# A change to a kernel

A Trainium2 kernel in raw Bass. Each change is traced through the code before it is run; then its result is given, and at the end why.

## The inputs

From the reference program:

~~~python
D_MODEL = 1024
BATCH = 1
SEQ = 256
DEPTH = 1
MEM_LEN = 256
EPS = 1e-6
S5_WIDTH = 512
S5_GROUP = 16
S5_GROUPS = S5_WIDTH // S5_GROUP
S5_STATE = 64
SGU_WIDTH = 1024
SGU_HEADS = 8
SGU_HEAD_DIM = SGU_WIDTH // SGU_HEADS
CHUNK = 128
XATTN_HEADS = 4
XATTN_HEAD_DIM = D_MODEL // XATTN_HEADS
D_FF = ((8 * D_MODEL // 3 + 255) // 256) * 256
OFF_U = S5_WIDTH
OFF_V = OFF_U + SGU_WIDTH
OFF_GA = OFF_V + SGU_WIDTH
OFF_GB = OFF_GA + D_MODEL
IN_COLS = OFF_GB + D_MODEL
DEPTH_2 = 2
HEAD_DIM = 64
NA_HEADS = 8
NA_WIDTH = NA_HEADS * HEAD_DIM
GRID_W = 64
NA_KH_MAX = 8
NA_KW = 16
NA_QCOLS = 16
NA_KCOLS = NA_QCOLS + NA_KW
SW_HEADS = 8
SW_KV_HEADS = 2
SW_GROUP = SW_HEADS // SW_KV_HEADS
SW_WIDTH = SW_HEADS * HEAD_DIM
SW_KV_WIDTH = SW_KV_HEADS * HEAD_DIM
SW_WINDOW = 128
SW_BLOCK = 128
ROT_DIM = HEAD_DIM // 4
ROPE_THETA = 500000.0
OFF_QNA = NA_WIDTH
OFF_KNA = 2 * NA_WIDTH
OFF_VNA = 3 * NA_WIDTH
OFF_QSW = OFF_VNA + SW_WIDTH
OFF_KSW = OFF_QSW + SW_KV_WIDTH
def setup_inputs(seed=0):
    out = dict(first_inputs(seed))
    for name, value in second_inputs(seed + 1).items():
        if name != "x":
            out[name + "_2"] = value
    return out
def setup_inputs(seed=0):
    import zlib
    import numpy as np
    out = dict(_drawn_inputs(seed))
    spreads = {}
    factors = {'mix_norm_g': 4.813,
     's5_lam_re': 64.0,
     's5_lam_im': 25.248,
     's5_log_step': 28.939,
     's5_b_re': 40.496,
     's5_b_im': 40.928,
     's5_c_re': 40.96,
     's5_c_im': 40.208,
     'sgu_ln_g': 8.0,
     'sgu_ln_b': 8.0,
     'sgu_bias': 7.67,
     'xattn_norm_g': 8.0,
     'mem_norm_g': 8.0,
     'ffn_norm_g': 4.039,
     'final_norm_g': 2.759,
     'emb_ln_g_2': 2.87,
     'emb_ln_b_2': 2.811,
     'b_gate_2': 8.0,
     'na_rpb_2': 8.0,
     'sw_sink_2': 8.0,
     'w_branch_na_2': 3.361,
     'w_branch_sw_2': 4.879,
     'w_out_2': 2.759}
    for name, (base, spread) in spreads.items():
        noise = np.random.default_rng([zlib.crc32(name.encode()), seed]).standard_normal(out[name].shape)
        drawn = base * np.exp(spread * noise) if base else spread * noise
        out[name] = __import__('jax').numpy.asarray(drawn.astype(out[name].dtype))
    for name, factor in factors.items():
        out[name] = (out[name] * factor).astype(out[name].dtype)
    return out
~~~

## The kernel

This version passes the check below. Parts that the changes do not touch are left out, as marked.

~~~python
from contextlib import ExitStack
import numpy as np
import concourse.bass as bass
from concourse import mybir
P = 128
TOK = 256
TB = TOK // P
D = 1024
KD = D // P
SLOTS = 7
CHUNK_F = 2048
BANKS = 8
# ... lines 13 to 15 left out
F32 = mybir.dt.float32
F32R = mybir.dt.float32r
I32 = mybir.dt.int32
AX_X = mybir.AxisListType.X
# ... lines 20 to 25 stand in the diff
MOE_CHUNKS = 3 * MOE_PER
CAP = P
OVER = (2 * TOK) // (CAP + 1)
PASSES = MOE_E + OVER + 1
# ... lines 30 to 51 left out
    chunks, after = [], {}
# ... lines 53 to 61 left out
def plan_chunks():
# ... lines 63 to 71 left out
        c += [("k8", f"w_out_{layer}", i) for i in range(4)]
        if layer == 0:
            c += ffn_chunks("dense", FF_STEPS)
    for e in range(MOE_E):
        c += moe_chunks(e)
    return c
def plan_units():
    u = []
    def add(name, n):
        u.extend((name, i) for i in range(n))
    add("t_x", 4)
# ... lines 83 to 90 stand in the diff
    add("k", 4)
    add("v", 4)
    add("sgu", 4)
    add("pb", 4)
# ... lines 95 to 128 left out
CHUNK_AT = {c: n for n, c in enumerate(CHUNKS)}
UNITS = plan_units()
UNIT_AT = {u: n for n, u in enumerate(UNITS)}
MOE_C0 = CHUNK_AT[("k8", "moe_gate", 0)]
assert len(CHUNKS) % SLOTS == 0 and MOE_C0 % SLOTS == 0 and MOE_CHUNKS % SLOTS == 0 and len(CHUNK_AT) == len(CHUNKS) and len(UNIT_AT) == len(UNITS)
def build(nc, a, out, stop=None):
    with ExitStack() as ctx:
        def sb(name, shape, dt=F32):
            return ctx.enter_context(nc.sbuf_tensor(name, shape, dt))
# ... lines 138 to 141 left out
        ident = sb("ident", [P, P])
        gains = sb("gains", [P, 4, KD])
        s5d = sb("s5d", [P, 4])
# ... lines 145 to 147 left out
        mv = sb("mv", [P, TB, 2])
        ve = sb("ve", [P, TB])
        sd = sb("sd", [P, TB])
        rstd = sb("rstd", [P, TB])
# ... lines 152 to 157 stand in the diff
        rsum = sb("rsum", [P, 2, TB])
        esink = sb("esink", [P, 2, TB])
        rt = sb("rt", [P, 12, TB, 8])
        mask = rt[:, 11, :, :]
# ... lines 162 to 166 left out
        psum = ctx.enter_context(nc.psum_tensor("psum", [P, BANKS, BF], F32))
        with ExitStack() as early:
            def region(name, shape, dt=F32):
                return early.enter_context(nc.sbuf_tensor(name, shape, dt))
            big = region("big", [P, 16384])
            xT = region("xT", [P, KD, TOK])
            memT = region("memT", [P, KD, TOK])
            r_zu = region("r_zu", [P, 2048])
            r_zv = region("r_zv", [P, 2048])
            r_ga = region("r_ga", [P, 2048])
            r_gb = region("r_gb", [P, 2048])
            r_k = region("r_k", [P, 2048])
            r_v = region("r_v", [P, 2048])
            uT = region("uT", [P, 4, TOK])
# ... lines 181 to 194 left out
        e_h = sb("e_h", [P, 2, 256])
        eT_h = sb("eT_h", [P, 2, 2, P], F32R)
        eT_l = sb("eT_l", [P, 2, 2, P], F32R)
        def view(region, lo, size, pat, **kw):
# ... lines 199 to 214 stand in the diff
        gbT = view(r_gb, 0, 2048, "p (k t) -> p k t", t=TOK)
        kT = view(r_k, 0, 2048, "p (k t) -> p k t", t=TOK)
        v_t = view(r_v, 0, 2048, "p (b d) -> p b d", b=TB)
        ygT = memT[:, 0:4, :]
        yaT = memT[:, 4:8, :]
        sbias = yaT.rearrange("p a t -> p (a t)")
        prob = view(r_zv, 0, 1024, "p (n b m) -> p n b m", n=2, b=TB)
        probT = view(r_zv, 1024, 1024, "p (n b l) -> p n b l", n=2, b=TB)
        logit = uT[:, :, :].rearrange("p a t -> p (a t)").rearrange("p (n b m) -> p n b m", n=2, b=TB)
        qT = zuT
        oT = xT
        silu = view(r_zu, 0, 1024, "p (n m) -> p n m", n=2)
        hT = view(r_zu, 1024, 1024, "p (n j t) -> p n j t", n=2, j=2)
        nabias = [view(big, 4096 * m, 4096, "p (h b m) -> p h b m", h=8, b=TB) for m in range(2)]
        bc = view(big, 8192, 7168, "p (n d) -> p n d", d=D)
        swmask = big[:, 15360:15872].rearrange("p (b m) -> p b m", b=TB)
        rope = big[:, 15872:15904].rearrange("p (b c f) -> p b c f", b=TB, c=2)
        wr = big[:, 15904:15968].rearrange("p (k e) -> p k e", e=8)
        before = big[:, 15968:16096]
        iota = big[:, 16096:16224]
        qk_t = view(r_gb, 0, 1536, "p (b d) -> p b d", b=TB)
        rtmp = view(r_zv, 0, 2048, "p (n b m) -> p n b m", n=8, b=TB)
        qnT = view(r_zu, 0, 1024, "p (k t) -> p k t", t=TOK)
        knT = view(r_zu, 1024, 1024, "p (k t) -> p k t", t=TOK)
        v_na = view(r_v, 0, 1024, "p (b d) -> p b d", b=TB)
        onT = view(r_v, 1024, 1024, "p (k t) -> p k t", t=TOK)
        qsT = view(r_k, 0, 1024, "p (k t) -> p k t", t=TOK)
        ksT = r_k[:, 1024:1280]
        v_sw = view(r_k, 1280, 256, "p (b d) -> p b d", b=TB)
        osT = view(memT[:, :, :].rearrange("p a t -> p (a t)"), 0, 1024, "p (k t) -> p k t", t=TOK)
# ... lines 245 to 248 left out
        loads = {n: sem("ld_" + n) for n in (
            "x", "mem", "ident", "gains", "prm", "b", "lnv", "sgu", "sbias", "s5d", "cw", "bgate", "sink",
            "nab", "bc0", "bcn", "consts")}
        dve_step = sem("dve_step")
        scan_step = sem("scan_step")
# ... lines 254 to 262 left out
        cneg_ready = sem("cneg_ready")
# ... lines 264 to 302 left out
        def bank(u):
            return psum[:, UNIT_AT[u] % BANKS, :]
        def open_unit(pe, u):
            n = UNIT_AT[u]
            if n >= BANKS:
                pe.wait_ge(bank_free[n % BANKS], n // BANKS)
        def close_unit(last, u):
            last.then_inc(bank_full[UNIT_AT[u] % BANKS], 1)
        def take_unit(eng, u):
            n = UNIT_AT[u]
            eng.wait_ge(bank_full[n % BANKS], n // BANKS + 1)
        def free_unit(last, u):
            last.then_inc(bank_free[UNIT_AT[u] % BANKS], 1)
        def evacuated(eng, u):
            n = UNIT_AT[u]
            eng.wait_ge(bank_free[n % BANKS], n // BANKS + 1)
        def halves(ap):
            return ap.rearrange("p (b c) -> p b c", b=2)
# ... lines 321 to 360 left out
        def _(pool):
            for q in range(4):
                take_unit(pool, ("y", q))
            for m in range(2):
                pool.dma_start(nabias[m], a["na_bias"][m]).then_inc(loads["nab"], 16)
            for n in range(7):
                pool.dma_start(bc[:, n, :], a["bc"][n:n + 1, :].to_broadcast([P, D])).then_inc(loads["bc0"], 16)
            pool.dma_start(swmask, a["sw_mask"]).then_inc(loads["consts"], 16)
            pool.dma_start(rope, a["rope"]).then_inc(loads["consts"], 16)
            pool.dma_start(wr, a["router"]).then_inc(loads["consts"], 16)
            pool.dma_start(before, a["before"]).then_inc(loads["consts"], 16)
            pool.dma_start(iota, a["iota"]).then_inc(loads["consts"], 16)
            for n in range(4):
                pool.wait_ge(xn_ready, 5 + n // 2)
                pool.dma_start(bc[:, 3 + n, :], a["bc"][7 + n:8 + n, :].to_broadcast([P, D])
                               ).then_inc(loads["bcn"], 16)
        @block.tensor
        def _(pe):
# ... lines 379 to 429 left out
            def attention(name, heads, kd, q_of, k_of, v_of, o_rows, dblocks):
                g0 = head0[name]
                for i in range(heads + 2):
# ... lines 433 to 452 left out
                    if 0 <= i - 2 < heads:
# ... lines 454 to 457 left out
                        r0, rn = o_rows(i - 2)
# ... lines 459 to 467 left out
            def product_gu(b, w, full):
                for j in range(2):
                    for k in range(KD):
                        last = nc.tensor.matmul(psum[:, b, j * TOK:(j + 1) * TOK], w[:, k, j * P:(j + 1) * P],
                                                xT[:, k, :], start=(k == 0), stop=(k == KD - 1))
# ... lines 473 to 503 left out
            pe.wait_ge(loads["ident"], 16)
# ... lines 505 to 508 left out
            evacuated(pe, ("t_x", 3))
            for i in range(2):
                form_a(("xa", i), ("k8", "w_in", i), xT)
# ... lines 512 to 534 stand in the diff
                form_a(("ga", i), ("k8", "w_in", 10 + i), xT)
            for i in range(4):
                form_a(("gb", i), ("k8", "w_in", 14 + i), xT)
            evacuated(pe, ("t_mem", 3))
# ... lines 539 to 543 left out
            pe.wait_ge(loads["sgu"], 16)
            pe.wait_ge(loads["sbias"], 16)
            pe.wait_ge(ones_ready, 1)
            for u in range(4):
                open_unit(pe, ("sgu", u))
                for j in range(2):
                    hd = 2 * u + j
                    for b in range(TB):
                        o = bank(("sgu", u))[:, j * TOK + b * P:j * TOK + (b + 1) * P]
                        nc.tensor.matmul(o, zv[:, b, hd * P:(hd + 1) * P], sguT[:, hd, :], start=True, stop=False)
                        last = nc.tensor.matmul(o, ones[0:1, :], sbias[0:1, hd * P:(hd + 1) * P],
                                                start=False, stop=True)
                close_unit(last, ("sgu", u))
            evacuated(pe, ("sgu", 3))
# ... lines 558 to 574 stand in the diff
            pe.wait_ge(ya_ready, 2)
            for c in range(2):
                form_a4("pa", ("k4", "w_proj_a", c), yaT, 2 * c)
            pe.wait_ge(m_ready, 4)
# ... lines 579 to 582 left out
            evacuated(pe, ("t_xattn", 3))
            for i in range(4):
                form_a(("q", i), ("k8", "w_q", i), xT)
            evacuated(pe, ("q", 3))
            evacuated(pe, ("v", 3))
            attention("x", 4, 2, lambda i, k: qT[:, 2 * i + k, :], lambda i, k: kT[:, 2 * i + k, :],
                      lambda i, j, m: v_t[:, m, (2 * i + j) * P:(2 * i + j + 1) * P], lambda i: (0, P), 2)
            evacuated(pe, ("x_o", 3))
# ... lines 591 to 594 left out
            evacuated(pe, ("t_ffn", 3))
            ffn("ffn", FF_STEPS, UNIT_AT[("t_in0", 0)])
            for m in range(2):
# ... lines 598 to 600 left out
                evacuated(pe, (f"t_in{m}", 3))
                for i in range(5):
                    form_b((f"projb{m}", i), ("k8", f"w_in_{m}", i), xT)
                for i in range(4):
                    form_a((f"qk{m}", i), ("k8", f"w_in_{m}", 5 + i), xT)
                for i in range(4):
                    form_a((f"ga{m}", i), ("k8", f"w_in_{m}", 9 + i), xT)
                pe.wait_ge(qk_roped, m + 1)
                for u in range(3):
                    open_unit(pe, (f"t_sw{m}", u))
# ... lines 611 to 643 left out
            pe.wait_ge(loads["consts"], 80)
# ... lines 645 to 747 left out
        def _(act):
            def load(dst, src, name):
                act.dma_start(dst, src).then_inc(loads[name], 16)
            load(h[:, :, :], a["x"].rearrange("a (b p) d -> p (a b) d", p=P), "x")
            load(x_mem, a["mem"].rearrange("a (b p) d -> p (a b) d", p=P), "mem")
            load(ident[:, :], a["ident"], "ident")
            load(gains[:, :, :], a["gains"], "gains")
            load(pt[:, 0:3, :], a["s5_prm"], "prm")
# ... lines 756 to 761 stand in the diff
            stds = [0]
            def std():
                stds[0] += 1
                act.wait_ge(var_ready, stds[0])
                nc.scalar.activation(sd[:, :], ve[:, :], ACT.Sqrt).then_inc(std_ready, 1)
            def copy_T(u0, dst, gain=None):
                for u in range(4):
                    take_unit(act, (u0, u))
                    for j in range(2):
                        src = bank((u0, u))[:, j * TOK:(j + 1) * TOK]
                        k = 2 * u + j
                        if gain is None:
                            last = nc.scalar.activation(dst[:, k, :], src, ACT.Copy)
                        else:
                            last = nc.scalar.activation(dst[:, k, :], src, ACT.Identity,
                                                        scale=gains[:, gain, k:k + 1])
                    free_unit(last, (u0, u))
            def out_of(u, dst, func):
                take_unit(act, u)
                free_unit(nc.scalar.activation(dst, halves(bank(u)), func), u)
            def attention(name, heads, direct, dst_of, rows_of, dblocks, sink_of=None):
                g0 = head0[name]
                for i in range(heads + 2):
# ... lines 785 to 796 left out
                    if 0 <= i - 1 < heads:
                        u, g = (name + "_t", i - 1), g0 + i - 1
                        take_unit(act, u)
                        last = nc.scalar.activation(probT[:, g % 2, :, :], halves(bank(u)), ACT.Copy)
                        free_unit(last, u)
                    if 0 <= i - 2 < heads:
                        u = (name + "_o", i - 2)
                        take_unit(act, u)
                        r0, rn = rows_of(i - 2)
                        src = bank(u)[r0:r0 + rn, 0:dblocks * TOK]
                        last = nc.scalar.activation(dst_of(i - 2), src if dblocks == 1 else halves(src), ACT.Copy)
                        free_unit(last, u)
# ... lines 809 to 816 left out
            act.wait_ge(loads["gains"], 16)
            copy_T("t_x", xT, 0)
            std()
            copy_T("t_mem", memT, 1)
            for i in range(2):
                out_of(("xa", i), uT[:, 2 * i:2 * i + 2, :], ACT.Copy)
            act.wait_ge(prm_exp, 1)
            nc.scalar.activation(pt[:, 20, :], pt[:, 12, :], ACT.Sin)
            nc.scalar.activation(pt[:, 21, :], pt[:, 12, :], ACT.Sin, scale=0.5).then_inc(sin_ready, 1)
# ... lines 826 to 848 stand in the diff
            for i in range(4):
                out_of(("v", i), v_t[:, :, i * 256:(i + 1) * 256], ACT.Copy)
            act.dma_start(sbias[0:1, :], a["sgu_bias"]).then_inc(loads["sbias"], 16)
            for q in range(4):
                evacuated(act, ("y", q))
                nc.scalar.activation(ygT[:, q, :], ygT[:, q, :], ACT.Gelu_apprx_tanh).then_inc(yg_ready, 1)
            for i in range(2):
                take_unit(act, ("glu", i))
                last = nc.scalar.activation(yaT[:, 2 * i:2 * i + 2, :], halves(bank(("glu", i))), ACT.Sigmoid)
                free_unit(last, ("glu", i))
            std()
            copy_T("t_xattn", xT, 2)
            for i in range(4):
                out_of(("q", i), qT[:, 2 * i:2 * i + 2, :], ACT.Copy)
            attention("x", 4, True, lambda i: oT[:, 2 * i:2 * i + 2, :], lambda i: (0, P), 2)
            std()
            copy_T("t_ffn", xT, 3)
# ... lines 866 to 868 left out
            act.wait_ge(loads["bgate"], 16)
            for m in range(2):
                copy_T(f"t_in{m}", xT)
                for i in range(2):
                    out_of((f"projb{m}", i), v_na[:, :, i * 256:(i + 1) * 256], ACT.Copy)
                for i in range(2):
                    out_of((f"projb{m}", 2 + i), qk_t[:, :, i * 256:(i + 1) * 256], ACT.Copy)
                u = (f"projb{m}", 4)
                take_unit(act, u)
                nc.scalar.activation(qk_t[:, :, 512:640], halves(bank(u))[:, :, 0:128], ACT.Copy)
                last = nc.scalar.activation(v_sw, halves(bank(u))[:, :, 128:256], ACT.Copy)
                free_unit(last, u)
                for i in range(2):
                    out_of((f"qk{m}", i), qnT[:, 2 * i:2 * i + 2, :], ACT.Copy)
                for i in range(2):
                    out_of((f"qk{m}", 2 + i), knT[:, 2 * i:2 * i + 2, :], ACT.Copy)
                def gates(name, dst, col0):
                    for i in range(4):
                        take_unit(act, (name, i))
# ... lines 888 to 913 left out
            def move_xe(n):
                act.wait_ge(gathered, n)
                nc.scalar.activation(xe_h[:, :, :].rearrange("p (b k) m -> p b (k m)", b=2), psum[:, 6:8, :],
                                     ACT.Copy).then_inc(xe_high, 1)
            def move_pickT(n):
                act.wait_ge(pickT_full, n)
                nc.scalar.activation(pickT[:, :, :], halves(psum[:, 3, 0:TOK]), ACT.Copy).then_inc(pickT_ready, 1)
            def high_part(p, n):
                act.wait_ge(slot_full[n % SLOTS], p * (16 * MOE_CHUNKS // SLOTS)
                            + 16 * (MOE_C0 // SLOTS + n // SLOTS + 1))
                nc.scalar.activation(w_h[:, n % SPLITS, :], ring[:, n % SLOTS, :], ACT.Copy).then_inc(w_high, 1)
# ... lines 925 to 932 left out
            with act.Fori(0, n_pass) as p:
                for n in range(-1, len(chunks)):
                    if n >= 0:
                        for what, s in after.get(n, []):
# ... lines 937 to 940 left out
                            else:
                                act.wait_ge(hT_full, p * MOE_PER + (s + 1))
                                nc.scalar.activation(eT_h[:, s % 2, :, :],
                                                     halves(psum[:, 2, 256 * (s % 2):256 * (s % 2) + 256]),
                                                     ACT.Copy).then_inc(hT_high, 1)
# ... lines 946 to 951 left out
                nc.scalar.activation(o_h[:, :, :], psum[:, 4:6, :], ACT.Copy).then_inc(oe_high, 1)
# ... lines 953 to 959 left out
        def _(dve):
            V = nc.vector
            steps = [0]
            def link(ins):
                steps[0] += 1
                ins.then_inc(dve_step, 1)
                dve.wait_ge(dve_step, steps[0])
            norms = [0]
            def stats(src, rms, eps):
# ... lines 969 to 976 left out
                if rms:
                    link(V.tensor_tensor(msq[:, :], mv[:, :, 0], mv[:, :, 0], ALU.mult))
                    link(V.tensor_tensor(msq[:, :], msq[:, :], mv[:, :, 1], ALU.add))
                    V.tensor_scalar(ve[:, :], msq[:, :], eps, None, ALU.add).then_inc(var_ready, 1)
# ... lines 981 to 1064 left out
            dve.wait_ge(loads["x"], 16)
            stats(h, True, EPS)
            scaled(xn, h, xn_ready)
            dve.wait_ge(loads["mem"], 16)
            stats(x_mem, True, EPS)
            scaled(n_mem, x_mem, memn_ready)
            row = lambda n: pt[:, n, :]
            LR, LI, LS, STEP, X, KF, R, H, KI, ER = range(10)
            ANG, KA, MAG, NR, ARE, AIM, CRE, CIM, T1, T2 = 12, 10, 11, 13, 14, 15, 16, 17, 18, 19
            SN, SH = 20, 21
            magic = 1.5 * 2.0 ** 23
            def exp_of(dst, src):
                link(V.tensor_scalar(row(X), row(src), -87.0, 88.0, ALU.max, ALU.min))
                link(V.tensor_scalar(row(KF), row(X), 1.4426950408889634, magic, ALU.mult, ALU.add))
                link(V.tensor_scalar(row(KF), row(KF), magic, None, ALU.subtract))
                link(V.scalar_tensor_tensor(row(R), row(KF), -0.693359375, row(X), ALU.mult, ALU.add))
                link(V.scalar_tensor_tensor(row(R), row(KF), 2.12194440e-4, row(R), ALU.mult, ALU.add))
                link(V.tensor_scalar(row(H), row(R), 1.0 / 5040, None, ALU.mult))
                for c in (1.0 / 720, 1.0 / 120, 1.0 / 24, 1.0 / 6, 0.5, 1.0):
                    link(V.scalar_tensor_tensor(row(H), row(H), c, row(R), ALU.add, ALU.mult))
                link(V.tensor_scalar(row(KI).bitcast(I32), row(KF), 127.0, 2.0 ** 23, ALU.add, ALU.mult))
                link(V.scalar_tensor_tensor(row(dst), row(H), 1.0, row(KI), ALU.add, ALU.mult))
            dve.wait_ge(loads["prm"], 16)
            exp_of(STEP, LS)
            link(V.tensor_tensor(row(MAG), row(LR), row(STEP), ALU.mult))
            exp_of(ER, MAG)
            link(V.tensor_tensor(row(ANG), row(LI), row(STEP), ALU.mult))
            link(V.tensor_scalar(row(KA), row(ANG), 1.0 / (2 * np.pi), magic, ALU.mult, ALU.add))
            link(V.tensor_scalar(row(KA), row(KA), magic, None, ALU.subtract))
            c1 = 6.28125
            c2 = float(np.float32(np.floor((2 * np.pi - c1) * 2 ** 21) / 2 ** 21))
            c3 = float(2 * np.pi - c1 - c2)
# ... lines 1097 to 1112 stand in the diff
            link(V.tensor_tensor(row(MAG), row(T1), row(T2), ALU.add))
            link(V.reciprocal(row(MAG), row(MAG)))
            V.tensor_tensor(row(T1), row(NR), row(LR), ALU.mult)
            V.tensor_tensor(row(T2), row(AIM), row(LI), ALU.mult)
            V.tensor_tensor(row(CRE), row(AIM), row(LR), ALU.mult)
            link(V.tensor_tensor(row(CIM), row(NR), row(LI), ALU.mult))
            V.tensor_tensor(row(T1), row(T1), row(T2), ALU.add)
            link(V.tensor_tensor(row(CIM), row(CRE), row(CIM), ALU.subtract))
            V.tensor_tensor(row(CRE), row(T1), row(MAG), ALU.mult)
            link(V.tensor_tensor(row(CIM), row(CIM), row(MAG), ALU.mult))
# ... lines 1123 to 1136 stand in the diff
            for b in range(TB):
                last = V.tensor_scalar(zv[:, b, :], zv[:, b, :], mv[:, b, 0:1], rstd[:, b:b + 1],
                                       ALU.subtract, ALU.mult)
            link(last)
            for b in range(TB):
                last = V.tensor_tensor(zv[:, b, :], zv[:, b, :], ln_v[:, 0, :], ALU.mult)
            link(last)
# ... lines 1144 to 1174 stand in the diff
                zs = zuT[:, 2 * u:2 * u + 2, :]
                last = V.tensor_tensor(zs, zs, halves(bank(("sgu", u))), ALU.mult)
                free_unit(last, ("sgu", u))
            evacuated(dve, ("gb", 3))
            for i in range(4):
                take_unit(dve, ("pb", i))
                gs = gbT[:, 2 * i:2 * i + 2, :]
                last = V.tensor_tensor(gs, gs, halves(bank(("pb", i))), ALU.mult)
                free_unit(last, ("pb", i))
# ... lines 1184 to 1191 stand in the diff
                ys = yaT[:, 2 * i:2 * i + 2, :]
                V.tensor_tensor(ys, ys, ygT[:, 2 * i:2 * i + 2, :], ALU.mult).then_inc(ya_ready, 1)
            def merge(name, first):
                for i in range(4):
                    take_unit(dve, (name, i))
                    gs = gaT[:, 2 * i:2 * i + 2, :]
                    last = V.tensor_tensor(gs, gs, halves(bank((name, i))), ALU.mult)
                    free_unit(last, (name, i))
                    evacuated(dve, (name, i))
# ... lines 1201 to 1204 left out
            evacuated(dve, ("out", 3))
# ... lines 1206 to 1210 left out
            evacuated(dve, ("xo", 3))
# ... lines 1212 to 1215 left out
            dve.wait_ge(loads["bc0"], 16 * 7)
# ... lines 1217 to 1223 left out
            dve.wait_ge(loads["nab"], 32)
            dve.wait_ge(loads["consts"], 80)
            dve.wait_ge(loads["sink"], 16)
            for m in range(2):
                evacuated(dve, (f"projb{m}", 4))
# ... lines 1229 to 1261 left out
                if m == 1:
                    dve.wait_ge(loads["bcn"], 16 * 4)
# ... lines 1264 to 1287 left out
            V.tensor_tensor(rt[:, 7, :, 0:1], v2, v1, ALU.subtract).then_inc(rexp_in, 1)
# ... lines 1289 to 1329 left out
            def move_xe(n):
                dve.wait_ge(xe_high, n)
                V.tensor_tensor(xe_l[:, :, :].rearrange("p (b k) m -> p b (k m)", b=2), psum[:, 6:8, :],
                                xe_h[:, :, :].rearrange("p (b k) m -> p b (k m)", b=2).bitcast(F32),
                                ALU.subtract).then_inc(xe_split, 1)
            V.tensor_copy(h_h[:, :, :], h[:, :, :]).then_inc(h_high, 1)
            dve.wait_ge(h_high, 1)
            V.tensor_tensor(h_l[:, :, :], h[:, :, :], h_h[:, :, :].bitcast(F32), ALU.subtract).then_inc(h_split, 1)
            def low_part(p, n):
                dve.wait_ge(w_high, p * MOE_CHUNKS + (n + 1))
                V.tensor_tensor(w_l[:, n % SPLITS, :], ring[:, n % SLOTS, :], w_h[:, n % SPLITS, :].bitcast(F32),
                                ALU.subtract).then_inc(w_split, 1)
# ... lines 1342 to 1353 left out
            with dve.Fori(0, n_pass) as p:
                for n in range(-1, len(chunks)):
                    for what, s in after.get(n, []):
# ... lines 1357 to 1364 left out
                        else:
                            dve.wait_ge(hT_high, p * MOE_PER + (s + 1))
                            V.tensor_tensor(eT_l[:, s % 2, :, :],
                                            halves(psum[:, 2, 256 * (s % 2):256 * (s % 2) + 256]),
                                            eT_h[:, s % 2, :, :].bitcast(F32), ALU.subtract).then_inc(hT_moved, 1)
# ... lines 1370 to 1374 left out
                V.tensor_tensor(o_l[:, :, :], psum[:, 4:6, :], o_h[:, :, :].bitcast(F32),
                                ALU.subtract).then_inc(oe_split, 1)
# ... lines 1377 to 1382 left out
            dve.wait_ge(loads["bcn"], 16 * 4)
            dve.wait_ge(y_added, n_pass * 4 + 4)
            layer_norm(ysum, bc[:, 5, :], bc[:, 6, :], LN_EPS).then_inc(out_ready, 1)
def weight_stream(w):
    out = np.empty((len(CHUNKS), P, CHUNK_F), np.float32)
    for n, (kind, name, i) in enumerate(CHUNKS):
        m = w[name]
        if m.ndim == 3:
            per = MOE_PER
# ... lines 1392 to 1409 left out
def layout(i):
    f = {k: np.asarray(v) for k, v in i.items()}
    per = pair_heads()
# ... lines 1413 to 1428 left out
    def states(v):
# ... lines 1430 to 1432 left out
    s5_c = np.zeros((P, 2, BLK, 2, S5_C), np.float32)
# ... lines 1434 to 1477 left out
~~~

## The check

Each version is built for the chip and then run in the instruction-level simulator with its race detector on. The run must end, and the outputs must be finite and agree with the reference within bounds. A version can fail by a data race, a semaphore race, a deadlock, NaN or inf, wrong values, a read of memory that it has not written, or a refusal by the build. The simulator fills memory that was never written with NaN and refuses most reads of bytes that still belong to an earlier tile.

## Change 1, to the kernel above

~~~diff
--- before.py
+++ after.py
@@ -20,6 +20,8 @@
 S5_G, S5_P, S5_C = 32, 64, 16
 PAIRS = S5_G // 2
 BLK = 2 * PAIRS
+SPAN = 2
+SCAN = TOK // SPAN
 FF_STEPS = 2816 // 256
 MOE_E = 8
 MOE_PER = 3584 // 256
@@ -83,8 +85,9 @@
     add("t_mem", 4)
     add("xa", 2)
     add("zv", 4)
-    add("t_b", 4)
-    add("bu", BLK)
+    add("t_b", 8)
+    add("bu", BLK // 2)
+    add("kmat", 1)
     add("zu", 4)
     add("ga", 4)
     add("gb", 4)
@@ -152,6 +155,7 @@
         msq = sb("msq", [P, TB])
         lam_a = sb("lam_a", [P, 2, 2, BLK])
         scan_t = sb("scan_t", [P, 3, 2, BLK])
+        kmat = sb("kmat", [P, 2, 4, 32])
         mx = sb("mx", [P, 2, TB])
         negm = sb("negm", [P, 2, TB])
         ssum = sb("ssum", [P, 2, TB])
@@ -199,16 +203,18 @@
             return region[:, lo:lo + size].rearrange(pat, **kw)
         x_mem = view(big, 0, 2048, "p (b d) -> p b d", b=TB)
         n_mem = view(big, 2048, 2048, "p (b d) -> p b d", b=TB)
-        states = big[:, :].rearrange("p (t r k) -> p t r k", r=2, k=BLK)
+        states = view(big, 0, SCAN * 2 * BLK, "p (t r k) -> p t r k", r=2, k=BLK)
         xn = view(r_gb, 0, 2048, "p (b d) -> p b d", b=TB)
         ln_v = view(r_k, 0, 2048, "p (a d) -> p a d", a=2)
         b_raw = view(r_zu, 0, 1024, "p (r k c) -> p r k c", r=2, k=BLK)
         pt = view(r_zu, 1024, 1024, "p (n k) -> p n k", k=BLK)
         b_tmp = view(r_v, 0, 1024, "p (r k c) -> p r k c", r=2, k=BLK)
-        b_wide = view(r_ga, 0, 2048, "p (r k g c) -> p r k g c", r=2, k=BLK, g=2)
-        b_wide_f = r_ga
-        bT = view(r_v, 0, 2048, "p (n m) -> p n m", m=P)
-        cw = xT[:, :, :].rearrange("p a t -> p (a t)").rearrange("p (r k m) -> p r k m", r=2, k=BLK)
+        b_wide_f = [r_ga[:, :], big[:, 8192:10240]]
+        b_wide = [w.rearrange("p (r k g c) -> p r k g c", r=2, k=BLK, g=2) for w in b_wide_f]
+        bT = [w.rearrange("p (n m) -> p n m", m=P) for w in (r_v[:, :], big[:, 10240:12288])]
+        cw = view(big, 12288, 2048, "p (r k m) -> p r k m", r=2, k=BLK)
+        cw_lam = view(big, 14336, 2048, "p (r k m) -> p r k m", r=2, k=BLK)
+        c_tmp = view(r_zu, 0, 1024, "p (k m) -> p k m", k=BLK)
         zuT = view(r_zu, 0, 2048, "p (k t) -> p k t", t=TOK)
         zv = view(r_zv, 0, 2048, "p (b d) -> p b d", b=TB)
         gaT = view(r_ga, 0, 2048, "p (k t) -> p k t", t=TOK)
@@ -512,23 +518,39 @@
             for i in range(4):
                 form_b(("zv", i), ("k8", "w_in", 2 + i), xT)
             pe.wait_ge(bwide_ready, 1)
-            for u in range(4):
+            for u in range(8):
                 open_unit(pe, ("t_b", u))
                 for j in range(4):
+                    n = 4 * (u % 4) + j
                     last = nc.tensor.transpose(bank(("t_b", u))[:, j * P:(j + 1) * P],
-                                               b_wide_f[:, (4 * u + j) * P:(4 * u + j + 1) * P], ident[:, :])
+                                               b_wide_f[u // 4][:, n * P:(n + 1) * P], ident[:, :])
                 close_unit(last, ("t_b", u))
-            evacuated(pe, ("t_b", 3))
+            evacuated(pe, ("t_b", 7))
             evacuated(pe, ("xa", 1))
-            for blk in range(BLK):
-                pair = blk % PAIRS
-                r0 = 32 * (pair % 4)
-                open_unit(pe, ("bu", blk))
-                for r in range(2):
-                    last = nc.tensor.matmul(bank(("bu", blk))[:, r * TOK:(r + 1) * TOK],
-                                            bT[r0:r0 + 32, r * 8 + blk // 4, :],
-                                            uT[r0:r0 + 32, pair // 4, :], start=True, stop=True)
-                close_unit(last, ("bu", blk))
+            for u in range(BLK // 2):
+                open_unit(pe, ("bu", u))
+                for j in range(2):
+                    blk = 2 * u + j
+                    pair = blk % PAIRS
+                    r0 = 32 * (pair % 4)
+                    ch = uT[r0:r0 + 32, pair // 4, :]
+                    earlier, later = (ch[:, 0::2], ch[:, 1::2]) if blk < PAIRS else (ch[:, ::-2], ch[:, 254::-2])
+                    for r in range(2):
+                        o = bank(("bu", u))[:, (2 * j + r) * SCAN:(2 * j + r + 1) * SCAN]
+                        nc.tensor.matmul(o, bT[1][r0:r0 + 32, r * 8 + blk // 4, :], earlier, start=True, stop=False)
+                        last = nc.tensor.matmul(o, bT[0][r0:r0 + 32, r * 8 + blk // 4, :], later,
+                                                start=False, stop=True)
+                close_unit(last, ("bu", u))
+            pe.wait_ge(cneg_ready, 1)
+            open_unit(pe, ("kmat", 0))
+            for d in range(2):
+                for pair in range(PAIRS):
+                    i, q = pair % 4, pair // 4
+                    for r in range(2):
+                        last = nc.tensor.matmul(bank(("kmat", 0))[32 * i:32 * i + 32, (4 * d + q) * 32:(4 * d + q + 1) * 32],
+                                                b_wide[0][:, r, d * PAIRS + pair, :, :].rearrange("p g c -> p (g c)"),
+                                                cw[:, r, d * PAIRS + pair, :], start=(r == 0), stop=(r == 1))
+            close_unit(last, ("kmat", 0))
             for i in range(4):
                 form_a(("zu", i), ("k8", "w_in", 6 + i), xT)
             for i in range(4):
@@ -558,17 +580,24 @@
             for i in range(4):
                 form_a(("pb", i), ("k8", "w_proj_b", i), zuT)
             pe.wait_ge(scan_done, 1)
-            pe.wait_ge(cneg_ready, 1)
+            evacuated(pe, ("kmat", 0))
             for q in range(4):
                 open_unit(pe, ("y", q))
                 for i in range(4):
-                    pair = 4 * q + i
-                    for n in range(4):
-                        d, r = n // 2, n % 2
-                        blk = d * PAIRS + pair
-                        rhs = states[:, :, r, blk] if d == 0 else states[:, ::-1, r, blk]
-                        last = nc.tensor.matmul(bank(("y", q))[32 * i:32 * i + 32, 0:TOK],
-                                                cw[:, r, blk, :], rhs, start=(n == 0), stop=(n == 3))
+                    fwd, bwd = 4 * q + i, PAIRS + 4 * q + i
+                    rows = slice(32 * i, 32 * i + 32)
+                    for odd in range(2):
+                        o = bank(("y", q))[rows, odd * SCAN:(odd + 1) * SCAN]
+                        nc.tensor.matmul(o, kmat[rows, odd, q, :], uT[rows, q, odd::2], start=True, stop=False)
+                        for r in range(2):
+                            if odd:
+                                nc.tensor.matmul(o, cw[:, r, fwd, :], states[:, :, r, fwd], start=False, stop=False)
+                                last = nc.tensor.matmul(o[:, 0:SCAN - 1], cw_lam[:, r, bwd, :],
+                                                        states[:, SCAN - 2::-1, r, bwd], start=False, stop=(r == 1))
+                            else:
+                                nc.tensor.matmul(o, cw[:, r, bwd, :], states[:, ::-1, r, bwd], start=False, stop=False)
+                                last = nc.tensor.matmul(o[:, 1:SCAN], cw_lam[:, r, fwd, :],
+                                                        states[:, 0:SCAN - 1, r, fwd], start=False, stop=(r == 1))
                 close_unit(last, ("y", q))
             pe.wait_ge(yg_ready, 4)
             form_a4("glu", ("k4", "s5_w_glu", 0), ygT, 0)
@@ -756,6 +785,7 @@
             load(b_raw, a["s5_b"], "b")
             load(ln_v, a["sgu_ln"].rearrange("(o a) d -> o a d", o=1).to_broadcast([P, 2, D]), "lnv")
             load(sguT[:, :, :], a["sgu_w"], "sgu")
+            load(cw, a["s5_c"], "cw")
             load(s5d[:, :], a["s5_d"], "s5d")
             load(bgate[:, :, :], a["b_gate"], "bgate")
             load(sink[:, :, :], a["sink"].rearrange("(o a) d -> o a d", o=1).to_broadcast([P, 2, 8]), "sink")
@@ -826,23 +856,27 @@
             for i in range(4):
                 out_of(("zv", i), zv[:, :, i * 256:(i + 1) * 256], ACT.Gelu_apprx_tanh)
             std()
-            for u in range(4):
+            for u in range(8):
                 take_unit(act, ("t_b", u))
-                last = nc.scalar.activation(bT[:, 4 * u:4 * u + 4, :],
+                n = 4 * (u % 4)
+                last = nc.scalar.activation(bT[u // 4][:, n:n + 4, :],
                                             bank(("t_b", u)).rearrange("p (n m) -> p n m", m=P), ACT.Copy)
                 free_unit(last, ("t_b", u))
-            for blk in range(0, BLK, 2):
-                take_unit(act, ("bu", blk))
-                dst = states[:, :, :, blk] if blk < PAIRS else states[:, ::-1, :, blk]
-                last = nc.scalar.activation(dst.rearrange("p t r -> p r t"), halves(bank(("bu", blk))), ACT.Copy)
-                free_unit(last, ("bu", blk))
+            for u in range(0, BLK // 2, 2):
+                take_unit(act, ("bu", u))
+                last = nc.scalar.activation(states[:, :, :, 2 * u:2 * u + 2].rearrange("p t r k -> p k r t"),
+                                            bank(("bu", u)).rearrange("p (k r t) -> p k r t", k=2, r=2), ACT.Copy)
+                free_unit(last, ("bu", u))
+            take_unit(act, ("kmat", 0))
+            last = nc.scalar.activation(kmat[:, :, :, :].rearrange("p d q m -> p (d q m)"),
+                                        bank(("kmat", 0))[:, 0:256], ACT.Copy)
+            free_unit(last, ("kmat", 0))
             for i in range(4):
                 out_of(("zu", i), zuT[:, 2 * i:2 * i + 2, :], ACT.Gelu_apprx_tanh)
             for i in range(4):
                 out_of(("ga", i), gaT[:, 2 * i:2 * i + 2, :], ACT.Sigmoid)
             for i in range(4):
                 out_of(("gb", i), gbT[:, 2 * i:2 * i + 2, :], ACT.Sigmoid)
-            act.dma_start(cw, a["s5_c"]).then_inc(loads["cw"], 16)
             act.wait_ge(zvn_ready, 1)
             for i in range(4):
                 out_of(("k", i), kT[:, 2 * i:2 * i + 2, :], ACT.Copy)
@@ -1097,16 +1131,20 @@
             for c in (c1, c2, c3):
                 link(V.scalar_tensor_tensor(row(ANG), row(KA), -c, row(ANG), ALU.mult, ALU.add))
             V.tensor_scalar(row(ANG), row(ANG), -3.1415925, 3.1415925, ALU.max, ALU.min).then_inc(prm_exp, 1)
-            link(V.memset(b_wide_f[:, :], 0.0))
+            for w in b_wide_f:
+                last = V.memset(w, 0.0)
+            link(last)
             dve.wait_ge(sin_ready, 1)
             link(V.tensor_tensor(row(SH), row(SH), row(SH), ALU.mult))
             link(V.tensor_scalar(row(SH), row(SH), -2.0, 1.0, ALU.mult, ALU.add))
             V.tensor_tensor(row(ARE), row(ER), row(SH), ALU.mult)
             link(V.tensor_tensor(row(AIM), row(ER), row(SN), ALU.mult))
+            V.tensor_tensor(row(T1), row(ARE), row(ARE), ALU.mult)
+            link(V.tensor_tensor(row(T2), row(AIM), row(AIM), ALU.mult))
             for r in range(2):
-                V.tensor_copy(lam_a[:, 0, r, :], row(ARE))
-            V.tensor_scalar(lam_a[:, 1, 1, :], row(AIM), -1.0, None, ALU.mult)
-            V.tensor_copy(lam_a[:, 1, 0, :], row(AIM))
+                V.tensor_tensor(lam_a[:, 0, r, :], row(T1), row(T2), ALU.subtract)
+            V.scalar_tensor_tensor(lam_a[:, 1, 0, :], row(ARE), 2.0, row(AIM), ALU.mult, ALU.mult)
+            V.scalar_tensor_tensor(lam_a[:, 1, 1, :], row(ARE), -2.0, row(AIM), ALU.mult, ALU.mult)
             link(V.tensor_scalar(row(NR), row(ARE), -1.0, None, ALU.add))
             V.tensor_tensor(row(T1), row(LR), row(LR), ALU.mult)
             link(V.tensor_tensor(row(T2), row(LI), row(LI), ALU.mult))
@@ -1123,14 +1161,31 @@
             dve.wait_ge(loads["b"], 16)
             cre = row(CRE).unsqueeze(2).to_broadcast([P, BLK, S5_C])
             cim = row(CIM).unsqueeze(2).to_broadcast([P, BLK, S5_C])
-            for out_r, (r0, r1, op) in enumerate(((0, 1, ALU.subtract), (1, 0, ALU.add))):
-                V.tensor_tensor(b_tmp[:, 0], b_raw[:, r0], cre, ALU.mult)
-                link(V.tensor_tensor(b_tmp[:, 1], b_raw[:, r1], cim, ALU.mult))
-                for g in range(2):
-                    rows = slice(64 * g, 64 * g + 64)
-                    last = V.tensor_tensor(b_wide[rows, out_r, :, g, :], b_tmp[rows, 0], b_tmp[rows, 1], op)
-                link(last)
+            for n in range(2):
+                for out_r, (r0, r1, op) in enumerate(((0, 1, ALU.subtract), (1, 0, ALU.add))):
+                    V.tensor_tensor(b_tmp[:, 0], b_raw[:, r0], cre, ALU.mult)
+                    link(V.tensor_tensor(b_tmp[:, 1], b_raw[:, r1], cim, ALU.mult))
+                    for g in range(2):
+                        rows = slice(64 * g, 64 * g + 64)
+                        last = V.tensor_tensor(b_wide[n][rows, out_r, :, g, :], b_tmp[rows, 0], b_tmp[rows, 1], op)
+                    link(last)
+                if n == 0:
+                    V.tensor_tensor(row(T1), row(CRE), row(ARE), ALU.mult)
+                    V.tensor_tensor(row(T2), row(CIM), row(AIM), ALU.mult)
+                    V.tensor_tensor(row(MAG), row(CRE), row(AIM), ALU.mult)
+                    link(V.tensor_tensor(row(CIM), row(CIM), row(ARE), ALU.mult))
+                    V.tensor_tensor(row(CRE), row(T1), row(T2), ALU.subtract)
+                    link(V.tensor_tensor(row(CIM), row(CIM), row(MAG), ALU.add))
             V.memset(msq[:, :], 0.0).then_inc(bwide_ready, 1)
+            dve.wait_ge(loads["cw"], 16)
+            link(V.tensor_scalar(cw[:, 1], cw[:, 1], -1.0, None, ALU.mult))
+            lam_re = row(ARE).unsqueeze(2).to_broadcast([P, BLK, 32])
+            lam_im = row(AIM).unsqueeze(2).to_broadcast([P, BLK, 32])
+            for r, (one, other, op) in enumerate(((0, 1, ALU.add), (1, 0, ALU.subtract))):
+                V.tensor_tensor(cw_lam[:, r], cw[:, one], lam_re, ALU.mult)
+                link(V.tensor_tensor(c_tmp, cw[:, other], lam_im, ALU.mult))
+                link(V.tensor_tensor(cw_lam[:, r], cw_lam[:, r], c_tmp, op))
+            V.memset(msq[:, :], 0.0).then_inc(cneg_ready, 1)
             evacuated(dve, ("zv", 3))
             stats(zv, False, EPS)
             dve.wait_ge(loads["lnv"], 16)
@@ -1144,31 +1199,32 @@
             for b in range(TB):
                 last = V.tensor_tensor(zv[:, b, :], zv[:, b, :], ln_v[:, 1, :], ALU.add)
             last.then_inc(zvn_ready, 1)
-            for blk in range(1, BLK, 2):
-                take_unit(dve, ("bu", blk))
-                dst = states[:, :, :, blk] if blk < PAIRS else states[:, ::-1, :, blk]
-                last = V.tensor_copy(dst.rearrange("p t r -> p r t"), halves(bank(("bu", blk))))
-                free_unit(last, ("bu", blk))
-            evacuated(dve, ("bu", BLK - 1))
-            evacuated(dve, ("bu", BLK - 2))
-            per = 5
-            ops = 4
-            with dve.Fori(0, (TOK - 1) // per) as t:
+            for u in range(1, BLK // 2, 2):
+                take_unit(dve, ("bu", u))
+                last = V.tensor_copy(states[:, :, :, 2 * u:2 * u + 2].rearrange("p t r k -> p k r t"),
+                                     bank(("bu", u)).rearrange("p (k r t) -> p k r t", k=2, r=2))
+                free_unit(last, ("bu", u))
+            evacuated(dve, ("bu", BLK // 2 - 1))
+            evacuated(dve, ("bu", BLK // 2 - 2))
+            ops = 3
+            def scan_at(prev, cur, done):
+                V.tensor_tensor(scan_t[:, 0:2, :, :], prev.to_broadcast([P, 2, 2, BLK]), lam_a[:, :, :, :],
+                                ALU.mult).then_inc(scan_step, 1)
+                dve.wait_ge(scan_step, done + 1)
+                V.tensor_tensor(scan_t[:, 2], scan_t[:, 0], scan_t[:, 1, ::-1, :], ALU.add).then_inc(scan_step, 1)
+                dve.wait_ge(scan_step, done + 2)
+                cur = cur.rearrange("p a r k -> p (a r) k")
+                V.tensor_tensor(cur, scan_t[:, 2], cur, ALU.add).then_inc(scan_step, 1)
+                dve.wait_ge(scan_step, done + 3)
+            per = 6
+            turns = (SCAN - 1) // per
+            with dve.Fori(0, turns) as t:
                 for j in range(per):
-                    def at(o):
-                        return states[:, bass.ds(t * per + (j + o), 1), :, :].rearrange("p a r k -> p (a r) k")
-                    prev, cur = at(0), at(1)
-                    done = t * (ops * per) + ops * j
-                    V.tensor_tensor(scan_t[:, 0], prev, lam_a[:, 0], ALU.mult).then_inc(scan_step, 1)
-                    V.tensor_tensor(scan_t[:, 1, ::-1, :], prev, lam_a[:, 1], ALU.mult).then_inc(scan_step, 1)
-                    dve.wait_ge(scan_step, done + 1)
-                    V.tensor_tensor(scan_t[:, 2], scan_t[:, 0], cur, ALU.add).then_inc(scan_step, 1)
-                    dve.wait_ge(scan_step, done + 3)
-                    V.tensor_tensor(cur, scan_t[:, 2], scan_t[:, 1], ALU.add).then_inc(scan_step, 1)
-                    dve.wait_ge(scan_step, done + 4)
+                    scan_at(states[:, bass.ds(t * per + j, 1), :, :], states[:, bass.ds(t * per + (j + 1), 1), :, :],
+                            t * (ops * per) + ops * j)
+            for m in range(turns * per + 1, SCAN):
+                scan_at(states[:, m - 1:m, :, :], states[:, m:m + 1, :, :], ops * (m - 1))
             V.memset(msq[:, :], 0.0).then_inc(scan_done, 1)
-            dve.wait_ge(loads["cw"], 16)
-            V.tensor_scalar(cw[:, 1], cw[:, 1], -1.0, None, ALU.mult).then_inc(cneg_ready, 1)
             evacuated(dve, ("zu", 3))
             for u in range(4):
                 take_unit(dve, ("sgu", u))
@@ -1184,8 +1240,10 @@
             dve.wait_ge(loads["s5d"], 16)
             for q in range(4):
                 take_unit(dve, ("y", q))
-                last = V.scalar_tensor_tensor(ygT[:, q, :], uT[:, q, :], s5d[:, q:q + 1],
-                                              bank(("y", q))[:, 0:TOK], ALU.mult, ALU.add)
+                last = V.scalar_tensor_tensor(ygT[:, q, :].rearrange("p (j e) -> p j e", e=2),
+                                              uT[:, q, :].rearrange("p (j e) -> p j e", e=2), s5d[:, q:q + 1],
+                                              bank(("y", q))[:, 0:TOK].rearrange("p (e j) -> p j e", e=2),
+                                              ALU.mult, ALU.add)
                 free_unit(last, ("y", q))
             for i in range(2):
                 evacuated(dve, ("glu", i))
~~~

### Trace

**Step 1. The diff, in order.**
- Constants: SPAN 2, SCAN 128.
- Units: `t_b` 4→8, `bu` 32→16, new `kmat`, 11 fewer in all, so later banks shift.
- New SBUF tensor `kmat`, 1 KiB per partition.
- Views: `states` becomes big[0:8192], second `b_wide` [8192:10240], second `bT` [10240:12288], `cw` [12288:14336], `cw_lam` [14336:16384], `c_tmp` in `r_zu`.
- PE: eight transposes units, paired `bu`, `kmat`, new `y`.
- ACT: `cw` loaded at the start, new evacuations, old DMA removed.
- DVE: squared lambda, two B products, `cw_lam`, `cneg_ready` moved early, shorter scan, interleaved `y` read.

**Step 2. Units and banks.** With the plan order, t_b = 14..21, bu = 22..37, kmat = 38, zu = 39..42, ga = 43..46, gb = 47..50. PE opens them in that order. bu 0 (n=22, bank 6) waits `bank_free[6] >= 2`, met by units 6 and 14. bu 8 (n=30, bank 6) waits 3, met by bu 0. bu 15 is n=37, bank 5. kmat (bank 6) waits 4, met by bu 8. ACT frees even bu and DVE odd bu. Since 22+u keeps parity, each bank's consecutive bu units are freed by one engine, and each reopening waits for the previous free. The wait counts are unambiguous here. Hidden lines 95 to 128 finish the plan; whether the fixed MoE banks depend on the unit count cannot be read.

**Step 3. Can the early `cneg_ready` wait deadlock?** DVE reaches it after `bwide_ready` and `loads["cw"]`, which needs only ACT's initial DMA. DVE then waits for zv, freed by ACT before `t_b`. ACT's `std()` needs DVE `stats(zv)`, also after `cneg_ready`. PE waits for it only after issuing bu. PE's bu 9 needs bu 1 freed by DVE, which comes after zvn; DVE does not wait for kmat on that path. No cycle.

**Step 4. Algebra, forward.** With x the state, x[2m+1] = λ²x[2m-1] + λB u[2m] + B u[2m+1]. `bT[1]` takes `earlier`, `bT[0]` takes `later`. Forward columns 0,2,..,254 and 1,3,..,255 match. Backward, `::-2` gives 255,253,..,1 and `254::-2` gives 254,..,0: 128 each, reversed time. λB: CRE·ARE−CIM·AIM and CIM·ARE+CRE·AIM match. CIM is rewritten right after T2 reads it, with no wait. Is that a write over an unfinished read? VectorE is strict FIFO, and the Trainium skill's VectorE page warns only about read-after-write there, adding that an unheld next op may start earlier. The two ops stream the same row in ascending order, and one intervening op (MAG) separates them; neither is a wait or a drain. The values MAG, T1 and T2 are read only after the link.

**Step 5. Scan.** `lam_a[:,0]` = are²−aim². `lam_a[:,1,0]` = 2·are·aim, `lam_a[:,1,1]` its negative. The reversed add gives real = re·p_re − im·p_im, imaginary = re·p_im + im·p_re. Broadcast [P,1,2,32] to [P,2,2,32] matches the output. turns = 127//6 = 21. First wait values are 1,2,3; t=10, j=0 gives 181..183; t=20, j=5 gives done = 375 and ends at 378. The tail m=127 uses done = 3·126 = 378, ending at 381. All 127 steps run, and every read follows a wait.

**Step 6. Output equations.** Even time 2j: backward state index 127−j, hence `::-1`; forward `cw_lam` times states[j−1] in columns 1..127. Odd time: forward states[j]; backward reversed index 254−2j, so `states[126−j]`, from `SCAN-2::-1`, 127 columns. K for even is d=0, for odd d=1. `cw_lam`: cw0·re + cw1·im, and cw1·re − cw0·im, where cw1 is already negated. kmat is [channel, output] in rows 32i, exactly the lhsT orientation needed. DVE's psum view "(e j) -> j e" reassembles time order.

**Step 7. Written bits.** In y quadrant i the even group starts, finishes, then the odd group starts on columns 128..255. The second start clears bits but keeps data. Partial accumulates fall on columns that the kmat matmul wrote. The stop is given on only 127 columns; the PSUM page says `last_mm` has no effect. In kmat each two-matmul group finishes before the next start. In bu the same holds for its four column ranges.

**Step 8. Row tiles in bu.** Unit 0 now holds blk 0 (`r0`=0) and blk 1 (`r0`=32), both writing all 128 partitions of one bank, with no wait. The PSUM page says that two TensorE writes from different row tiles into one bank and quadrant can raise PSUM_COLLISION. The old form gave each blk its own bank. Does a line order them? None does beyond queue order; the TensorE page says matmuls complete in program order but may overlap across row groups. This is a true chip hazard. Whether the simulator's detector models two matmuls of one engine this way is not shown. y's 32-row kmat product precedes full-height ones sharing its row group, as `sgu` mixes K=128 and K=1 in the opposite order, so overlap is less likely there.

**Step 9. Storage lifetimes.** `cw` lands in big beyond x_mem and n_mem (0..4096), so the early DMA meets no owner. `b_tmp` in `r_v` is finished before `bwide_ready`, and ACT writes `bT[0]` through take `t_b`. `c_tmp` overlays `b_raw`, whose last reads are linked. ACT writes `zuT` only after PE passed `cneg_ready`, so `pt` and `c_tmp` are finished. `b_wide[0]` is read by kmat, then `gaT` is written after take `ga`. Pool overwrites big after all four y takes, by which time PE has finished cw and states. PE's kmat SBUF read follows `evacuated(pe, ("kmat", 0))`. uT survives until attention logits.

**Step 10. Operand rules.** ACT and DVE state writes have three free dimensions, fp32, SBUF destination, PSUM source. Output starts 32i match column tiles. `b_wide` halves start at 0 or 64 for both inputs. The 1 KiB growth is small; no total can be formed.

**Step 11. Weighing.** Algebra, counts and lifetimes hold. The riskiest new access is the pair of row tiles in one bu bank, closed by no printed line except in-order completion on PE; a bank conflict is the leading failure. Hidden bank planning is second. A pass is forecast, moderately, because every cross-engine access is ordered.

Verdict before the run: it passes the check (chance of passing: 66 in 100).

### Result

The version failed with a data race.

~~~text
PsumBankConflict: PSUM bank conflict (core 0): PE WRITE(psum) and the earlier PE WRITE(psum) both use PSUM bank 6, partitions 0-31, and nothing orders them: the earlier instruction is PE instruction #164 and engine PE is only synchronized with PE instructions through #160. PSUM collision: two Tensor Engine matmuls from different row tiles (stationary operands at SBUF partitions 0 and 32, tiling mode 32x128) write the same PSUM bank quadrant (partitions 0-127 and 0-127) without ordering. The PE array runs different row tiles of one tiling mode concurrently; on trn2 this is NRT error 1004 (PSUM_COLLISION) at 4 or more fp32 columns per matmul and silently wrong sums at 1-2 columns.
Prior Instruction I-565 :  PE Matmult out=[dt.float32@psum_set+3200:[[4096, 128], [1, 128]]] in=[dt.float32@uT_set+1:[[1024, 32], [2, 128]], dt.float32@r_v_set+1024:[[2048, 32], [1, 128]]] start_tensor_calc=False stop_tensor_calc=True tile_size=(32, 128) tile_position=(0, 0) 
Current Instruction I-566 :  PE Matmult out=[dt.float32@psum_set+3328:[[4096, 128], [1, 128]]] in=[dt.float32@uT_set+32768:[[1024, 32], [2, 128]], dt.float32@big_set+534528:[[16384, 32], [1, 128]]] start_tensor_calc=True stop_tensor_calc=False tile_size=(32, 128) tile_position=(32, 0) 
~~~

## Trying a fix

Step 8 found this fault. PE I-565 is block 0 of `("bu", 0)` at row 0, bank 6; I-566 is block 1 at row 32, same bank, with no wait between. A repair must give both blocks of each unit one row tile, in the matmuls and in both engines' evacuations.

~~~diff
--- before.py
+++ after.py
@@ -531,5 +531,5 @@
                 open_unit(pe, ("bu", u))
                 for j in range(2):
-                    blk = 2 * u + j
+                    blk = 8 * (u // 4) + u % 4 + 4 * j
                     pair = blk % PAIRS
                     r0 = 32 * (pair % 4)
@@ -865,5 +865,6 @@
             for u in range(0, BLK // 2, 2):
                 take_unit(act, ("bu", u))
-                last = nc.scalar.activation(states[:, :, :, 2 * u:2 * u + 2].rearrange("p t r k -> p k r t"),
+                b0 = 8 * (u // 4) + u % 4
+                last = nc.scalar.activation(states[:, :, :, b0:b0 + 5:4].rearrange("p t r k -> p k r t"),
                                             bank(("bu", u)).rearrange("p (k r t) -> p k r t", k=2, r=2), ACT.Copy)
                 free_unit(last, ("bu", u))
@@ -1202,5 +1203,6 @@
             for u in range(1, BLK // 2, 2):
                 take_unit(dve, ("bu", u))
-                last = V.tensor_copy(states[:, :, :, 2 * u:2 * u + 2].rearrange("p t r k -> p k r t"),
+                b0 = 8 * (u // 4) + u % 4
+                last = V.tensor_copy(states[:, :, :, b0:b0 + 5:4].rearrange("p t r k -> p k r t"),
                                      bank(("bu", u)).rearrange("p (k r t) -> p k r t", k=2, r=2))
                 free_unit(last, ("bu", u))
~~~

Unit u now holds blocks b and b+4, whose `pair % 4` agree, so every write to its bank comes from one row tile. The sixteen units cover blocks 0 to 31 once, never mixing directions, and both evacuations use the same stride of 4. Unit and semaphore counts stay. In `y` the 32-row products of different tiles write different quadrants. The remaining risk is a later fault, in the partly covered `y` groups or in the left-out bank plan. Chance of passing: 77 in 100.

The patched version passed the check.

The run confirms that with blocks b and b+4 in each unit the check ends clean; the patched version was not run on a chip. The patch cures the fault: a `bu` unit now has one row tile, with no added wait. The packing of two blocks per bank and the shorter scan stay. Only the pairing of neighbouring blocks is given up. One row tile per unit is not the only repair, as "A repair must" had it: one block per unit, as before the change, or a wait between the two blocks for the first block's matmuls to complete would also order the writes. The doubts about `y` and the left-out bank plan brought no failure.

## Why change 1 failed

The Trainium skill's PSUM page decides it: two TensorE writes from different row tiles of one tiling mode must not meet unordered in one bank and quadrant, and disjoint columns do not help. Before the change each block had a unit of its own, and a bank passed from one block to the next only after the `bank_free` wait in `open_unit`. A chip would be harmed: the page measured error 1004 at 4 or more columns per matmul, and these write 128.

The trace in hindsight. Step 8 found the exact pair and called it a "true chip hazard". It then left open whether the check models two matmuls of one engine, although the check runs a race detector and the PSUM page states the hazard for two TensorE writes. The hazard was certain from the printed loop: every `bu` unit mixed two values of `r0` with no wait inside.

Step 11 turned this into a forecast of a pass by leaning on "in-order completion on PE" and on "every cross-engine access is ordered". Completion order does not keep two row tiles from writing at the same time; the TensorE page describes such matmuls as concurrent. Cross-engine ordering says nothing about a pair on one engine.

The second doubt, bank planning, did not show up: the patched version keeps the same unit plan and passes. Steps 2 and 5, on unit numbers and scan totals, hold.

To carry over. When a change packs several matmuls with K below 128 into one PSUM bank, list the start partition of each stationary operand; different row tiles of one mode writing the same quadrant with no wait or explicit drain between them collide, even on disjoint columns and one in-order queue.
